# A change to a kernel

A Trainium2 kernel in raw Bass. Each change is traced through the code before it is run; then its result is given, and at the end why.

## The inputs

From the reference program:

~~~python
D_MODEL = 1024
BATCH = 1
SEQ = 512
DEPTH = 1
GLA_HEADS = 4
GLA_DK_HEAD = 64
GLA_DV_HEAD = 128
GLA_DK = GLA_HEADS * GLA_DK_HEAD
GLA_DV = GLA_HEADS * GLA_DV_HEAD
GLA_GATE_RANK = 16
GLA_GATE_TAU = 16.0
GLA_CHUNK = 64
SWA_Q_HEADS = 8
SWA_KV_HEADS = 2
SWA_HEAD_DIM = 64
SWA_WINDOW = 128
SWA_BLOCK = 128
SWA_Q_DIM = SWA_Q_HEADS * SWA_HEAD_DIM
SWA_KV_DIM = SWA_KV_HEADS * SWA_HEAD_DIM
POOL_GROUPS = 4
POOL_GROUP_DIM = 128
POOL_DIM = POOL_GROUPS * POOL_GROUP_DIM
POOL_WINDOWS = (2, 4, 8, 16)
N_BRANCHES = 3
D_FF = 2816
CONV_WIDTH = 3
RMS_EPS = 1e-6
SPLIT_SIZES = (GLA_DK, GLA_DK, GLA_DV, GLA_GATE_RANK, GLA_DV,
               SWA_Q_DIM, SWA_KV_DIM, SWA_KV_DIM,
               POOL_DIM,
               N_BRANCHES * D_MODEL)
N_IN = sum(SPLIT_SIZES)
SPLIT_POINTS = tuple(int(v) for v in np.cumsum(SPLIT_SIZES)[:-1])
DEPTH_2 = 2
CHUNK = 64
QBLOCK = 128
N_A = DEPTH_2 // 2
N_B = DEPTH_2 - N_A
FOX_HEADS = 16
FOX_HEAD_DIM = 64
MLA_HEADS = 16
CONV_W = 3
def setup_inputs(seed=0):
    out = dict(first_inputs(seed))
    for name, value in second_inputs(seed + 1).items():
        if name != "x":
            out[name + "_2"] = value
    return out
def setup_inputs(seed=0):
    import zlib
    import numpy as np
    out = dict(_drawn_inputs(seed))
    spreads = {}
    factors = {'gla_b_gate': 2.723,
     'swa_sinks': 6.131,
     'ffn_conv_b': 6.574,
     'fox_norm_2': 8.0,
     'kv_in_norm_2': 8.0,
     'kv_norm_2': 8.0,
     'mla_norm_2': 8.0,
     'q_norm_2': 8.0,
     'ffn_norm_2': 7.84,
     'ffn_conv_b_2': 8.0,
     'final_norm_2': 2.839}
    for name, (base, spread) in spreads.items():
        noise = np.random.default_rng([zlib.crc32(name.encode()), seed]).standard_normal(out[name].shape)
        drawn = base * np.exp(spread * noise) if base else spread * noise
        out[name] = __import__('jax').numpy.asarray(drawn.astype(out[name].dtype))
    for name, factor in factors.items():
        out[name] = (out[name] * factor).astype(out[name].dtype)
    return out
~~~

## The kernel

This version passes the check below. Parts that the changes do not touch are left out, as marked.

~~~python
from contextlib import ExitStack
import numpy as np
import concourse.bass as bass
from concourse import mybir
ALU = mybir.AluOpType
ACT = mybir.ActivationFunctionType
AX = mybir.AxisListType
F32 = mybir.dt.float32
F32R = mybir.dt.float32r
BF16 = mybir.dt.bfloat16
U8 = mybir.dt.uint8
P = 128
T = 512
NT = T // P
D = 1024
KD = D // P
FF = 2816
KF = FF // P
# ... lines 19 to 21 left out
SLOT = BLOCKS * P
RING = 4
# ... lines 24 to 33 left out
POOL, SWA, GLA = 2, 1, 0
def merge_order():
    first = [("g", POOL, 0), ("g", POOL, 1), ("y", POOL, 0), ("y", POOL, 1), ("g", POOL, 2), ("g", POOL, 3),
# ... lines 37 to 50 left out
ARENA = 112 * 1024
ROWS = ((1, 384, 128), (2, 0, 256), (1, 0, 384), (0, 0, 512))
BANK_START = (False, True, True, True)
BY_BANK = ((3,), (2, 0), (1,))
COLS = ((0, 0, 512), (1, 0, 384), (2, 0, 256), (1, 384, 128))
# ... lines 56 to 60 left out
def linear_plan():
    chunks = []
    def add(*parts):
        col, out = 0, []
        for group, matrix, first, blocks in parts:
# ... lines 66 to 69 left out
    def whole(group, blocks=KD):
        for first in range(0, blocks, BLOCKS):
# ... lines 72 to 83 left out
    for first in range(0, KD, 2):
# ... lines 85 to 96 left out
    for half in range(2):
# ... lines 98 to 129 left out
    for first in range(0, MLA_H, BLOCKS):
# ... lines 131 to 136 left out
CHUNK_PARTS, PARTS, DONE, FREED = [], {}, {}, []
_n = 0
for _chunk in linear_plan():
    for _group, _, _first, _blocks, _col in _chunk:
# ... lines 141 to 148 left out
    bank, prior, last, turn = {}, {}, {}, 0
# ... lines 150 to 157 left out
        last[b] = DRAIN[group]
    return bank, prior
BANK, PRIOR = bank_table()
# ... lines 161 to 174 left out
NCONST = _at
def on_chip_model(nc, xT, weights, params, consts, masks16, masks8, gate_up, pool_w, rope, resets, outT):
    with ExitStack() as ctx:
        def sem(name):
            return ctx.enter_context(nc.semaphore(name))
# ... lines 180 to 192 left out
        WHI = low("WHI", [P, RING, SLOT], F32R)
        raw_at = low.at
        WLO = low("WLO", [P, RING, SLOT], F32R)
        RAW = nc.alloc_sbuf_tensor_at("RAW", [P, RING, SLOT], F32, offset=raw_at)
        arena = low.at
        keep = Region(arena + ARENA)
        X = keep("X", [P, KD, T])
        PAR = keep("PAR", [P, NPARAM])
        CON = keep("CON", [P, NCONST])
        M16 = keep("M16", [P, 5 * P], BF16)
        poolw_at = keep.at
        POOLW = keep("POOLW", [P, 4, P])
        RSTD = keep("RSTD", [P, T])
        sumsq_at = keep.at
# ... lines 207 to 212 stand in the diff
        RS = keep("RS", [P, 2, NT])
        mix = Region(arena)
        ft_at = mix.at
        FT = mix("FT", [P, 18, T])
        GV = mix("GV", [P, NT, 512])
        SV = mix("SV", [P, NT, P])
        M8 = mix("M8", [P, 7 * P], U8)
        MX = mix("MX", [P, 8])
        NMX = mix("NMX", [P, 8])
        DS = mix("DS", [P, 8])
        ES = mix("ES", [P, 8])
        SSUM = mix("SSUM", [P, 8])
        DEN = mix("DEN", [P, 8])
        F_LOW, F_K, F_Q, F_SK, F_SQ, F_PU, F_R = 0, 1, 3, 5, 6, 10, 14
# ... lines 227 to 236 left out
        SALL = tmp("SALL", [P, 2, NCHUNK, P])
        GUP = tmp("GUP", [P, 2 * P])
# ... lines 239 to 268 left out
        SP = over("SP", [P, 8, 2 * P], tmp_at + 16 * T * 4)
# ... lines 270 to 274 left out
        ACTH = ffn("ACTH", [P, KF, T], F32R)
        ACTL = ffn("ACTL", [P, KF, T], F32R)
# ... lines 277 to 280 left out
        QA = fox("QA", [P, 2, 2, 2, T], F32R)
# ... lines 282 to 290 left out
        VST = fox("VST", [P, 2, NT, P])
# ... lines 292 to 317 left out
        RSTDK = over("RSTDK", [P, T], poolw_at)
# ... lines 319 to 329 left out
        ACTL2_PARTS = [over("ACTL20", [P, 2 * KD, T], hh_at, F32R),
                       over("ACTL21", [P, KF - 2 * KD, T], arena + (2 * KD + KF) * T * 4, F32R)]
        def as_tiles(*tensors):
            return [t[:, j, :] for t in tensors for j in range(t.shape[1])]
        H = (as_tiles(HH), as_tiles(HL))
        H_OF = {"mla": (as_tiles(HMH), as_tiles(HML)), "ffnpre2": (as_tiles(HUH), as_tiles(HUL))}
        ACTS = [(as_tiles(ACTH), as_tiles(ACTL))] * 2 + [(as_tiles(ACTH2), as_tiles(*ACTL2_PARTS))]
        assert max(r.at for r in (mix, tmp, ffn, fox, mla)) <= arena + ARENA
        ps = ctx.enter_context(nc.psum_tensor("ps", [P, 8, T], F32))
        par_in, w_in, x_in = sem("par_in"), [sem(f"w_in{s}") for s in range(RING)], [sem(f"x_in{n}") for n in range(KD // 2)]
        const_in = sem("const_in")
        w_hi, w_lo = sem("w_hi"), sem("w_lo")
        lin_done, drained = sem("lin_done"), sem("drained")
        h_hi, h_lo, sq_done, sumsq, cleared = sem("h_hi"), sem("h_lo"), sem("sq_done"), sem("sumsq"), sem("cleared")
        stat_done, ln_done, rstd_done, x_done = sem("stat_done"), sem("ln_done"), sem("rstd_done"), sem("x_done")
        col_done, col_read = sem("col_done"), sem("col_read")
        g_l, g_z, g_act, g_dve = sem("g_l"), sem("g_z"), sem("g_act"), sem("g_dve")
        g_ex, g_dec, g_lev, g_s, g_sel = sem("g_ex"), sem("g_dec"), sem("g_lev"), sem("g_s"), sem("g_sel")
        g_kd, g_kt, g_kdt, g_ds, g_st, g_qe = (sem(n) for n in ("g_kd", "g_kt", "g_kdt", "g_ds", "g_st", "g_qe"))
        g_o, g_sq, g_ss, g_ln, g_rg, g_silu, g_r, g_hi = (
            sem(n) for n in ("g_o", "g_sq", "g_ss", "g_ln", "g_rg", "g_silu", "g_r", "g_hi"))
        s_s, s_m, s_e, s_p, s_t, s_turned, s_o, s_hi, s_y, s_dve = (
            sem(n) for n in ("s_s", "s_m", "s_e", "s_p", "s_t", "s_turned", "s_o", "s_hi", "s_y", "s_dve"))
        p_dve, p_d, p_o, p_hi, p_y = (sem(n) for n in ("p_dve", "p_d", "p_o", "p_hi", "p_y"))
        gated, mer_dve, merged, merged_tiles = (sem(n) for n in ("gated", "mer_dve", "merged", "merged_tiles"))
        tap, conv_done, act_done, ffn_dve, acts = (sem(n) for n in ("tap", "conv_done", "act_done", "ffn_dve", "acts"))
        post_dve = sem("post_dve")
        a_s, a_m, a_e, a_p, a_t, a_pt, a_o, a_hi, a_rs = (
            sem(n) for n in ("a_s", "a_m", "a_e", "a_p", "a_t", "a_pt", "a_o", "a_hi", "a_rs"))
        f_act, f_dve, f_qk, f_v, f_y = (sem(n) for n in ("f_act", "f_dve", "f_qk", "f_v", "f_y"))
        fq_hi, fk_hi, f_cum = (sem(n) for n in ("fq_hi", "fk_hi", "f_cum"))
        m_rot, m_dve, lat_hi, lat_done, m_y, cs_in = (
            sem(n) for n in ("m_rot", "m_dve", "lat_hi", "lat_done", "m_y", "cs_in"))
# ... lines 363 to 368 stand in the diff
                [("mixpre", 8, 8), ("mixpost", 8, 0), ("ffnpre0", 8, 8), ("ffnpost", 8, 0), ("fox", 8, 8),
                 ("ffnpre1", 8, 8), ("kvin", 8, 8), ("kvn", 2, 0), ("mla", 0, 8), ("qn", 6, 0), ("ffnpre2", 8, 8),
                 ("final", 8, 0)]):
            SQ_AT[site], HH_AT[site] = n_sq, n_hh
            n_sq, n_hh = n_sq + squares, n_hh + tiles
        for k, site in enumerate(["mixpre", "mixpost", "ffnpre0", "ffnpost", "fox", "ffnpre1", "kvin", "kvn", "qn",
                                  "ffnpre2", "final"]):
            STAT_AT[site] = k
        SITES = list(STAT_AT)
        def par(name, at=0, n=1):
            return PAR[:, bass.ds(PARAM[name] + at, n)]
        def con(name, n=1, at=0):
            return CON[:, CONST[name] + at:CONST[name] + at + n]
# ... lines 382 to 387 stand in the diff
            def __init__(self, eng, s, start=0):
                self.eng, self.s, self.n = eng, s, start
            def __call__(self, ins):
                self.n = self.n + 1
                ins.then_inc(self.s, 1)
                self.eng.wait_ge(self.s, self.n)
        block = ctx.enter_context(nc.Block())
        @block.sync
        def _(sp):
            def fetch(c):
                slot, cols = c % RING, chunk_cols(c)
                sp.dma_start(RAW[:, slot, 0:cols],
                             weights[c:c + 1, :, 0:cols].rearrange("a p n -> (a p) n")).then_inc(w_in[slot], 16)
            sp.dma_start(PAR[:, 0:PARAM["conv0"]], params[:, 0:PARAM["conv0"]]).then_inc(par_in, 16)
            for n in range(KD // 2):
                sp.dma_start(X[:, 2 * n:2 * n + 2, :], xT[:, 2 * n:2 * n + 2, :]).then_inc(x_in[n], 16)
                fetch(n)
            sp.dma_start(CON[:, :], consts).then_inc(const_in, 16)
            sp.dma_start(M16F[:, :], masks16).then_inc(const_in, 16)
            sp.dma_start(M8F[:, :], masks8).then_inc(const_in, 16)
            sp.dma_start(GUP[0:16, :], gate_up).then_inc(const_in, 16)
            sp.dma_start(RESET[:, :], resets).then_inc(const_in, 16)
            sp.dma_start(PAR[:, PARAM["conv0"]:NPARAM], params[:, PARAM["conv0"]:NPARAM]).then_inc(const_in, 16)
            sp.dma_start(POOLW[:, :, :], pool_w).then_inc(const_in, 16)
            for c in range(RING, CHUNKS):
                sp.wait_ge(lin_done, FREED[c - RING])
                fetch(c)
# ... lines 415 to 423 stand in the diff
            for c in range(CHUNKS):
                slot, cols = c % RING, chunk_cols(c)
                pool.wait_ge(w_hi, c + 1)
                pool.tensor_tensor(WLO[:, slot, 0:cols], RAW[:, slot, 0:cols],
                                   WHI[:, slot, 0:cols].bitcast(F32), ALU.subtract).then_inc(w_lo, 1)
        @block.tensor
        def _(pe):
            def split_mm(out, wh, wl, hh, hl, first, last):
                pe.matmul(out, wh, hh, start=first, stop=False)
                pe.matmul(out, wh, hl, start=False, stop=False)
                return pe.matmul(out, wl, hh, start=False, stop=last)
            def chunk_ready(c):
                pe.wait_ge(w_lo, c + 1)
            def bank_free(name):
                if PRIOR[name]:
                    pe.wait_ge(drained, PRIOR[name])
            def part(name, at, hi, lo, ready=None, tiles=None):
                c, first, blocks, col = PARTS[name][at]
                begin, end = tiles or (first, first + blocks)
                if begin == 0:
                    bank_free(name)
                chunk_ready(c)
                slot, last = c % RING, at == len(PARTS[name]) - 1
                for k in range(begin, end):
                    n = k - first
                    w = slice(col + n * P, col + (n + 1) * P)
                    if ready:
                        pe.wait_ge(ready[0], ready[1] + k + 1)
                    mm = split_mm(ps[:, BANK[name], :], WHI[:, slot, w], WLO[:, slot, w], hi[k], lo[k],
                                  k == 0, last and n == blocks - 1)
                if end == first + blocks:
                    mm.then_inc(lin_done, 1)
# ... lines 456 to 458 left out
            def token_part(name, at, width, hi, lo, last, rows, ready=None):
                if at == 0:
                    bank_free(name)
                c, first, blocks, col = PARTS[name][at]
                chunk_ready(c)
                slot, per = c % RING, width // P
                for n, r in enumerate(rows):
                    o, q = ps[:, BANK[name], n * width:(n + 1) * width], slice(r * P, (r + 1) * P)
                    for m in range(blocks // per):
# ... lines 468 to 472 left out
                        mm = pe.matmul(o, hi[k][:, q], WLO[:, slot, w], start=False, stop=k == last - 1)
                mm.then_inc(lin_done, 1)
            def stats(site, n):
                pe.wait_ge(sumsq, SQ_AT[site] + n + 2)
                pe.matmul(ps[:, 7, :], ones, SUMSQ[:, :], start=True, stop=True).then_inc(stat_done, 1)
# ... lines 478 to 484 left out
            def by_token_scale(site):
                pe.wait_ge(rstd_done, STAT_AT[site] + 1)
                for n in range(NT):
                    mm = pe.matmul(ps[:, 7, n:n + 1], RSTD[0:1, n * P:(n + 1) * P], CON[0:1, CONST["ones"]:CONST["ones"] + 1],
                                   start=True, stop=True)
                mm.then_inc(col_done, 1)
            def gla_scores(level):
                if level:
                    pe.wait_ge(g_lev, level)
                for pair in range(2):
                    if level:
                        pe.wait_ge(g_sel, 4 * (level - 1) + 2 * pair + 2)
                    for n in range(pair * 2, pair * 2 + 2):
                        for a in range(2):
                            for v in range(2):
# ... lines 500 to 506 left out
                                mm = pe.matmul(ps[:, 2 + 2 * v + pair, col:col + P], k_, q_, start=True, stop=True)
                    mm.then_inc(g_s, 1)
            def gla_turn_keys():
# ... lines 510 to 512 left out
                for n in range(NT):
                    for a in range(2):
                        mm = pe.transpose(ps[:, 2 + n // 2, n % 2 * 256 + a * P:n % 2 * 256 + (a + 1) * P],
                                          KT[:, a * T + n * P:a * T + (n + 1) * P], ident)
                mm.then_inc(g_kt, 1)
            def gla_states():
                pe.wait_ge(g_kdt, 2)
                for c in range(NCHUNK - 1):
                    rows, n = slice(c % 2 * 64, c % 2 * 64 + 64), c // 2
                    for h in range(GLA_H):
                        mm = pe.matmul(ps[h % 2 * 64:h % 2 * 64 + 64, 2 + 2 * (h // 2) + c % 2, c // 2 * P:(c // 2 + 1) * P],
# ... lines 524 to 526 left out
            def gla_outputs():
                pe.wait_ge(g_st, 2 * (NCHUNK - 1))
                pe.wait_ge(g_qe, 1)
                for h in range(GLA_H):
                    rows, a = slice(h % 2 * 64, h % 2 * 64 + 64), h // 2
                    for n in range(NT):
                        pe.matmul(ps[:, 2 + h, n * P:(n + 1) * P], GV[:, n, h * P:(h + 1) * P], ATT[:, h % 2 * 2 + n // 2, n % 2 * 2 + a, :],
                                  start=True, stop=False)
                        for c in (2 * n, 2 * n + 1):
                            if c:
                                mm = pe.matmul(ps[:, 2 + h, c * 64:(c + 1) * 64], SALL[rows, a, c, :],
# ... lines 538 to 550 left out
            def swa_scores(n):
# ... lines 552 to 558 left out
                for h in (0, 4, 1, 5, 2, 6, 3, 7):
# ... lines 560 to 562 left out
                    mm = pe.matmul(ps[:, 2 + h // 2, h % 2 * 256 + (2 - keys) * P:h % 2 * 256 + 256],
# ... lines 564 to 567 left out
            def swa_turn(n):
                pe.wait_ge(s_p, n + 1)
                for b in range(0 if n else 1, 2):
                    for v in range(2):
                        for g in range(4):
                            mm = pe.transpose(ps[:, 2 + 2 * b + v, g * P:(g + 1) * P],
                                              SP[:, SWA_G * v + g, b * P:(b + 1) * P], ident)
                mm.then_inc(s_t, 1)
            def swa_weigh(n):
                pe.wait_ge(s_turned, 4 * n + 4)
                pe.wait_ge(s_y, n) if n else pe.wait_ge(g_ln, GLA_H)
                for b in range(0 if n else 1, 2):
                    for v in range(2):
                        mm = pe.matmul(ps[v * 64:v * 64 + 64, 6, :], SV[:, n - 1 + b, v * 64:v * 64 + 64],
# ... lines 582 to 602 left out
            for a in range(2):
                mm = pe.matmul(ps[:, 2 + a, :], GUP[0:16, a * P:(a + 1) * P], FT[0:16, F_LOW, :], start=True, stop=True)
# ... lines 605 to 685 left out
            stats("mixpost", 8)
            def ffn(f):
                site = f"ffnpre{f}"
                h = H_OF.get(site, H)
                if f == 0:
                    for at in range(4):
                        for name in UP0_HEAD:
                            part(name, at, *h, by_tile(site))
                    stats(site, 8)
                for q in range(0 if f else 2, KF):
                    group(f"gate{f}.{q}", *h, by_tile(site) if q == 0 else None)
# ... lines 697 to 703 stand in the diff
            def causal_scores(B, pairs, full):
                for tiles in BY_BANK:
                    for i in tiles:
                        bank, col, length = ROWS[i]
                        own = ps[:, B + bank, col + i * P:col + (i + 1) * P]
                        for m, (q_, k_) in enumerate(pairs):
                            pe.matmul(ps[:, B + bank, col:col + length], q_[:, i * P:(i + 1) * P], k_[:, 0:length],
                                      start=m == 0, stop=False)
                        mm = pe.matmul(own, M16[:, 0:P], M16[:, full * P:(full + 1) * P], start=False, stop=True)
                    mm.then_inc(a_s, 1)
            def turn(n, B, probs):
                pe.wait_ge(a_p, n + 1)
                for bank, tiles in ((0, (0,)), (1, (1, 3)), (2, (2,))):
                    for j in tiles:
                        _, col, _ = COLS[j]
                        for i in range(j, NT):
                            rb, rc, _ = ROWS[i]
                            at = rb * T + rc + j * P
                            mm = pe.transpose(ps[:, B + bank, col + (i - j) * P:col + (i - j + 1) * P],
                                              probs[:, at:at + P], ident)
                    mm.then_inc(a_t, 1)
            def weigh(n, out, turned, values):
                pe.wait_ge(a_pt, n * 3 + 3)
                for j in range(NT):
                    bank, col, length = COLS[j]
                    mm = pe.matmul(out[:, j * P:T], values(j), turned[:, bank * T + col:bank * T + col + length],
                                   start=j == 0, stop=j == NT - 1)
                mm.then_inc(a_o, 1)
            for half in range(2):
# ... lines 733 to 739 left out
            def fox_scores(p, h):
                B, r = 2 + 3 * h, p % 2
                for i in (3, 2, 0, 1):
                    bank, col, _ = ROWS[i]
                    pe.matmul(ps[:, B + bank, col + i * P:col + (i + 1) * P], M16[:, 0:P], M16[:, 2 * P:3 * P],
                              start=BANK_START[i], stop=False, skip_group_check=True)
                for tiles in BY_BANK:
                    for i in tiles:
                        bank, col, length = ROWS[i]
                        for m in range(2):
                            mm = pe.matmul(ps[:, B + bank, col:col + length], QA[:, r, h, m, i * P:(i + 1) * P],
                                           KA[:, r, h, m, 0:length], start=False, stop=m == 1, skip_group_check=True)
                    mm.then_inc(a_s, 1)
            def fox_pair(p, r):
# ... lines 754 to 773 left out
                for j in range(NT):
                    bank, col, length = COLS[j]
                    for h in range(2):
                        half = slice(64 * h, 64 * h + 64)
                        mm = pe.matmul(ps[half, 7, j * P:T], VST[:, r, j, half],
                                       FPT[:, h, bank * T + col:bank * T + col + length],
                                       start=j == 0, stop=j == NT - 1)
                mm.then_inc(a_o, 2)
# ... lines 782 to 800 left out
            for n in range(NT):
                mm = pe.matmul(ps[:, 7, n:n + 1], RSTDK[0:1, n * P:(n + 1) * P],
                               CON[0:1, CONST["ones"]:CONST["ones"] + 1], start=True, stop=True)
            mm.then_inc(col_done, 1)
            for j in range(3, QLORA_K):
                group(f"dq.{j}", *H_OF["mla"])
            def mla_scores(n):
# ... lines 808 to 810 left out
                for i in (3, 2, 0, 1):
                    bank, col, _ = ROWS[i]
# ... lines 813 to 816 left out
                for tiles in BY_BANK:
                    for i in tiles:
                        bank, col, length = ROWS[i]
                        for m, (q_, k_) in enumerate(products):
                            mm = pe.matmul(ps[:, 2 + 3 * odd + bank, col:col + length], q_[:, i * P:(i + 1) * P],
                                           k_[:, 0:length], start=False, stop=m == len(products) - 1,
                                           skip_group_check=True)
                    mm.then_inc(a_s, 1)
# ... lines 825 to 866 left out
            stats("qn", 6)
            group("qr.0", *CQ_, (lat_done, LORA_K))
            group("qn.0", *CQ_)
            group("qn.1", *CQ_)
            for p in range(MLA_H // 2 - 1):
                mla_pair(p)
            last_pair(MLA_H // 2 - 1)
# ... lines 874 to 880 stand in the diff
            def casts(last):
                for c in range(cast[0], min(last + 1, CHUNKS)):
                    slot, cols = c % RING, chunk_cols(c)
                    act.wait_ge(w_in[slot], 16 * (c // RING + 1))
                    act.activation(WHI[:, slot, 0:cols], RAW[:, slot, 0:cols], ACT.Copy).then_inc(w_hi, 1)
                cast[0] = max(cast[0], last + 1)
            def apart():
# ... lines 888 to 890 left out
            def root(site, n, target):
                at = STAT_AT[site]
                act.wait_ge(stat_done, at + 1)
                act.activation(target[:, :], ps[:, 7, :], ACT.Ln, bias=con("eps"), scale=1.0 / n).then_inc(ln_done, 1)
                act.wait_ge(ln_done, at + 1)
                act.activation(target[:, :], target[:, :], ACT.Exp, scale=-0.5).then_inc(rstd_done, 1)
            def square(j, slot, source, site):
                act.wait_ge(sumsq, j + (SQ_AT[site] + 1))
                apart()
                act.activation(SQ[:, slot, :], source, ACT.Square).then_inc(sq_done, 1)
            def h_tile(j, slot, gain, site, squares=True):
                apart()
                act.activation(H_OF.get(site, H)[0][j], tile(X, j), ACT.Copy, scale=par(gain, j)).then_inc(h_hi, 1)
                if squares:
                    square(j, slot, tile(X, j), site)
            def each_tile(body, n=KD):
                for i in range(0, n // 2):
                    for k in range(2):
                        body(i * 2 + k, k)
            act.wait_ge(cleared, 1)
            act.activation(RSTD[:, 0:1], SUMSQ[:, 0:1], ACT.Square).then_inc(warm, 1)
# ... lines 912 to 922 left out
            def gla_level(level):
                act.wait_ge(g_ex, level)
                act.activation(EX[:, :], EX[:, :], ACT.Exp).then_inc(g_dec, 1)
# ... lines 926 to 929 left out
            act.activation(GL[:, :], GL[:, :], ACT.Exp, scale=-1.0).then_inc(g_act, 1)
            act.wait_ge(g_act, 2)
            act.activation(GL[:, :], GL[:, :], ACT.Ln, bias=con("one")).then_inc(g_act, 1)
# ... lines 933 to 945 left out
            act.activation(EBL[:, :, :], BC[:, :].rearrange("p (a c s) -> p a c s", a=2, s=GLA_CHUNK)[:, :, :, GLA_CHUNK - 1],
                           ACT.Exp).then_inc(g_act, 1)
# ... lines 948 to 950 left out
            act.activation(EX[:, :], BC[:, :], ACT.Exp).then_inc(g_dec, 1)
            casts(chunk_of("r1"))
            def pool_hi(g):
                act.wait_ge(p_o, g + 1)
                act.activation(YPH[:, g, :], ps[:, 7, :], ACT.Copy, scale=par("pscale", g)).then_inc(p_hi, 1)
# ... lines 956 to 994 left out
            def swa_exp(n):
                act.wait_ge(s_m, 2 * n + 2)
                for h in range(8):
                    act.activation(SP[:, h, :], ps[:, 2 + h // 2, h % 2 * 256:(h % 2 + 1) * 256], ACT.Exp,
                                   bias=NMX[:, h:h + 1], accum_out=SSUM[:, h:h + 1])
                act.activation(ES[:, :], DS[:, :], ACT.Exp).then_inc(s_e, 1)
# ... lines 1001 to 1035 left out
            casts(chunk_of("y1.2") + RING - 1)
            for j in range(3, KD):
                gate(*((SWA, j + 2) if j < 6 else (GLA, j - 6)))
                casts(chunk_of(f"y1.{j}") + RING - 1)
            for j in range(6):
                gate(GLA, j + 2)
                casts(chunk_of(f"y0.{j}") + RING - 1)
# ... lines 1043 to 1046 left out
            root("mixpost", D, RSTD)
            casts(chunk_of("gate0.0"))
            each_tile(lambda j, k: (act.wait_ge(x_done, j + 1), h_tile(j, k, "ffnpre0", "ffnpre0")))
            casts(chunk_of("gate0.2"))
            root("ffnpre0", D, RSTD)
            def ffn(f, down_body):
                func = ACT.Gelu_apprx_tanh if f == 0 else ACT.Silu
                for q in range(KF):
                    act.wait_ge(acts, q + (KF * f + 1))
                    for m, name in enumerate((f"gate{f}.{q}", f"val{f}.{q}")):
                        at = q * 8 + 4 * m
                        casts(chunk_of(name) + 3)
                        product(name)
                        apart()
                        act.activation(CV[:, m, :], U[:, m, 2:2 + T], ACT.Identity, bias=par(f"conv{f}", at + 3),
# ... lines 1062 to 1068 stand in the diff
            ffn(0, lambda j: square(j, j % 2, tile(FB, j), "ffnpost"))
            root("ffnpost", D, RSTD)
            casts(chunk_of("fv0.0"))
            each_tile(lambda j, k: (act.wait_ge(x_done, j + (KD + 1)), h_tile(j, k, "fox", "fox")))
            casts(chunk_of("foxf"))
            root("fox", D, RSTD)
            def softmax_exp(n, r, B, probs):
                for b, tiles in enumerate(BY_BANK):
                    act.wait_ge(a_m, n * 3 + (b + 1))
                    for i in tiles:
                        bank, col, length = ROWS[i]
                        last = act.activation(probs[:, bank * T + col:bank * T + col + length],
                                              ps[:, B + bank, col:col + length], ACT.Exp, bias=NM[:, r, i:i + 1],
                                              accum_out=SUM[:, r, i:i + 1])
                    last.then_inc(a_e, 1)
            def copy_turned(n, B, turned):
                for b, length in enumerate((T, T, 2 * P)):
# ... lines 1086 to 1091 left out
            act.activation(FZ[:, 1, :], FZ[:, 1, :], ACT.Exp, scale=-1.0).then_inc(f_act, 1)
            act.wait_ge(f_act, 2)
            act.activation(FZ[:, 1, :], FZ[:, 1, :], ACT.Ln, bias=con("one")).then_inc(f_act, 1)
# ... lines 1095 to 1098 left out
            def query_parts(p):
                product(f"fq.{p}")
                for h in range(2):
                    half = slice(64 * h, 64 * h + 64)
# ... lines 1103 to 1105 left out
            def key_parts(p):
                product(f"fk.{p}")
                for h in range(2):
                    half = slice(64 * h, 64 * h + 64)
# ... lines 1110 to 1145 left out
            for j in range(LORA_K):
                product(f"ckv{j}")
                act.activation(LH[:, j, :], CKV[:, j, :], ACT.Copy, scale=par("kvn", j)).then_inc(lat_hi, 1)
# ... lines 1149 to 1151 left out
            for j in range(QLORA_K):
                casts(chunk_of(f"dq.{j}") + 3)
                product(f"dq.{j}")
                act.activation(CQH[:, j, :], CQ[:, j, :], ACT.Copy, scale=par("qn", j)).then_inc(lat_hi, 1)
# ... lines 1156 to 1163 left out
            def rotated_hi(p):
                act.wait_ge(m_rot, p + 2)
                for h in range(2):
                    half = slice(64 * h, 64 * h + 64)
# ... lines 1168 to 1177 left out
            def mla_pair(p):
# ... lines 1179 to 1188 left out
                casts(chunk_of(f"kn.{b + 2}") + RING)
# ... lines 1190 to 1192 left out
                casts(chunk_of(f"qn.{b + 2}") + RING)
                mla_out(b)
            def last_pair(p):
# ... lines 1196 to 1198 left out
                casts(chunk_of(f"mv{p}.0") + RING)
                mla_turned(a)
                casts(chunk_of("mlao.0", 0) + RING)
                mla_out(a)
                casts(chunk_of("mlao.1", 0) + RING)
# ... lines 1204 to 1212 left out
            casts(chunk_of("qn.1") + 3)
            for p in range(MLA_H // 2 - 1):
                mla_pair(p)
            last_pair(MLA_H // 2 - 1)
            for j in range(KD):
                casts(chunk_of(f"mlao.{j}") + 3)
                product(f"mlao.{j}")
# ... lines 1220 to 1226 stand in the diff
            dve.sem_inc(acts, 1)
            dve.sem_inc(f_y, 1)
            dve.sem_inc(m_y, 2)
            clears = [0]
            def mul(out, a, b):
                return dve.tensor_tensor(out, a, b, ALU.mult)
            def stt(out, a, scalar, b, op0, op1):
                return dve.scalar_tensor_tensor(out, a, scalar, b, op0, op1)
            def clear_sum(site):
                if STAT_AT[site]:
                    dve.wait_ge(stat_done, STAT_AT[site])
                dve.memset(SUMSQ[:, :], 0.0).then_inc(cleared, 1)
                dve.wait_ge(cleared, STAT_AT[site] + 1)
            def add_square(j, slot, site):
                dve.wait_ge(sq_done, j + (SQ_AT[site] + 1))
                dve.wait_ge(sumsq, j + (SQ_AT[site] + 2))
                dve.tensor_tensor(SUMSQ[:, :], SUMSQ[:, :], SQ[:, slot, :], ALU.add).then_inc(sumsq, 1)
            def lo_tile(j, gain, site):
                dve.wait_ge(h_hi, j + (HH_AT[site] + 1))
                hi, lo = H_OF.get(site, H)
                stt(lo[j], tile(X, j), par(gain, j), hi[j].bitcast(F32), ALU.mult, ALU.subtract).then_inc(h_lo, 1)
            def scale_known(site):
                dve.wait_ge(rstd_done, STAT_AT[site] + 1)
            def each_tile(body, n=KD):
                for i in range(0, n // 2):
                    for k in range(2):
                        body(i * 2 + k, k)
# ... lines 1254 to 1265 left out
            def drain(name, out, factor=None):
                dve.wait_ge(lin_done, DONE[name])
                if factor is None:
                    mul(out, ps[:, BANK[name], :], RSTD[:, :]).then_inc(drained, 1)
                else:
                    stt(out, ps[:, BANK[name], :], factor, RSTD[:, :], ALU.mult, ALU.mult).then_inc(drained, 1)
            def drain_rows(name, out, r, rcol):
                dve.wait_ge(lin_done, DONE[name])
                dve.tensor_scalar(out, ps[:, BANK[name], :], rcol[:, r:r + 1], None, ALU.mult).then_inc(drained, 1)
# ... lines 1275 to 1365 left out
            for c in range(NCHUNK - 1):
                for a in range(2):
                    add = ps[:, 2 + 2 * a + c % 2, c // 2 * P:(c // 2 + 1) * P]
# ... lines 1369 to 1454 left out
            def swa_max(n):
# ... lines 1456 to 1458 left out
                dve.tensor_scalar(NMX[:, :], MX[:, :], -1.0, None, ALU.mult).then_inc(s_m, 1)
                dve.tensor_tensor(DS[:, :], par("sink", 0, 8), MX[:, :], ALU.subtract).then_inc(s_m, 1)
# ... lines 1461 to 1504 left out
            def ffn(f):
                dve.memset(U[:, :, 0:2], 0.0)
                scale_known(f"ffnpre{f}")
                steps = Steps(dve, ffn_dve, KF * 5 * f)
                for q in range(KF):
                    for m, name in enumerate((f"gate{f}.{q}", f"val{f}.{q}")):
                        drain(name, U[:, m, 2:2 + T])
                    for m in range(2):
                        dve.wait_ge(tap, q * 2 + (2 * KF * f + m + 1))
                        at = q * 8 + 4 * m
                        steps(stt(CV[:, m, :], U[:, m, 1:1 + T], par(f"conv{f}", at + 1), CV[:, m, :],
                                  ALU.mult, ALU.add))
                        last = stt(CV[:, m, :], U[:, m, 0:T], par(f"conv{f}", at), CV[:, m, :], ALU.mult, ALU.add)
# ... lines 1518 to 1521 left out
                    dve.wait_ge(act_done, q + (KF * f + 1))
                    steps(mul(CV[:, 1, :], CV[:, 0, :], CV[:, 1, :]))
                    hi, lo = ACTS[f]
                    steps(dve.tensor_scalar(hi[q], CV[:, 1, :], 1.0, None, ALU.mult))
                    dve.tensor_tensor(lo[q], CV[:, 1, :], hi[q].bitcast(F32), ALU.subtract).then_inc(acts, 1)
            def post_norm(site, nxt, done):
                scale_known(site)
                clear_sum(nxt)
                gain = {"mixpost": "mixpost", "ffnpost": "ffnpost"}[site]
                for i in range(0, KD // 2):
                    for k in range(2):
                        j = i * 2 + k
                        stt(tile(FB, j), tile(FB, j), par(gain, j), RSTD[:, :], ALU.mult, ALU.mult).then_inc(post_dve, 1)
                        dve.wait_ge(post_dve, j + (done + 1))
                        dve.tensor_tensor(tile(X, j), tile(X, j), tile(FB, j), ALU.add).then_inc(x_done, 1)
                    for k in range(2):
# ... lines 1538 to 1546 stand in the diff
                    if gain:
                        lo_tile(j, gain, site)
                    add_square(j, j % 2, site)
            def into_fb(stage, site):
                clear_sum(site)
                for j in range(KD):
                    name = f"{stage}.{j}"
                    dve.wait_ge(lin_done, DONE[name])
                    dve.tensor_scalar(tile(FB, j), ps[:, BANK[name], :], 1.0, None, ALU.mult).then_inc(drained, 1)
# ... lines 1556 to 1561 left out
            def row_maxima(n, r, B):
                for b, tiles in enumerate(BY_BANK):
                    dve.wait_ge(a_s, n * 3 + (b + 1))
                    for i in tiles:
                        bank, col, length = ROWS[i]
                        last = dve.tensor_reduce(NM[:, r, i:i + 1], ps[:, B + bank, col:col + length], AX.X, ALU.max,
                                                 negate=True)
                    last.then_inc(a_m, 1)
            def normalise(n, r, probs):
# ... lines 1571 to 1573 left out
                for i in range(NT):
                    bank, col, length = ROWS[i]
                    at = probs[:, bank * T + col:bank * T + col + length]
                    last = dve.tensor_scalar(at, at, RS[:, r, i:i + 1], None, ALU.mult)
# ... lines 1578 to 1584 left out
            dve.tensor_scalar(FZ[:, 0, :], FZ[:, 0, :], par("bfox"), None, ALU.add).then_inc(f_dve, 1)
# ... lines 1586 to 1601 left out
            HALVES = (slice(0, 64), slice(64, 128))
# ... lines 1603 to 1613 left out
            def key_rest(p):
# ... lines 1615 to 1617 left out
                for own, other, h in ((*HALVES, 0), (*HALVES[::-1], 1)):
                    last = dve.tensor_tensor(KA[own, p % 2, h, 1, :], KFULL[own, :],
# ... lines 1620 to 1701 left out
            def drain_k(n):
                name = f"kn.{n}"
                dve.wait_ge(lin_done, DONE[name])
                mul(KNF[:, n % 2, :], ps[:, BANK[name], :], RSTDK[:, :]).then_inc(drained, 1)
# ... lines 1706 to 1708 left out
            def drain_values(p, half):
                rows = (2 * half, 2 * half + 2)
                drain_by_token(f"mv{p}.{half}", MV[:, rows[0]:rows[1], :], rows, 2 * P, RCOL)
# ... lines 1712 to 1716 left out
            def rotated(p):
                dve.tensor_tensor(RT[:, :], TURNED[:, :], RT[:, :], ALU.add).then_inc(m_rot, 1)
# ... lines 1719 to 1751 left out
            scale_known("kvn")
            drain_k(0)
            drain_k(1)
            scale_known("qn")
# ... lines 1756 to 1766 left out
                mla_pair(p)
            last = MLA_H // 2 - 1
            mla_softmax(last)
            drain_values(last, 0)
            drain_values(last, 1)
            head_out(2 * last)
# ... lines 1773 to 1782 stand in the diff
def weight_chunks(i):
    w_in = i["w_in"][0]
    r = np.arange
    at = np.cumsum([0, 256, 256, 512, 16, 512, 512, 128, 128, 512, 3072])
    q, k, v, low, gate_r, sq, sk, sv, pu, gates = at[:10]
    m = {}
    def put(name, w, start, width=P):
        m[name] = groups_of(w, start + r(width))
    low_w = np.zeros((D, P), np.float32)
# ... lines 1792 to 1807 left out
    for j in range(KD):
        for b in range(3):
            put(f"g{b}.{j}", w_in, gates + b * D + j * P)
# ... lines 1811 to 1824 left out
    for first in range(0, P, FOX_H):
        gate[:, first:first + FOX_H] = fox[:, 3 * D:3 * D + FOX_H]
    put("foxf", gate, 0)
    for half in range(2):
# ... lines 1829 to 1843 left out
        for _, matrix, first, blocks, col in parts:
# ... lines 1845 to 1858 left out
    for first in range(0, P, FOX_H):
# ... lines 1860 to 1866 left out
def constants():
    con = np.zeros((P, NCONST), np.float32)
# ... lines 1869 to 1897 left out
def kernel(**inputs):
# ... lines 1899 to 1901 left out
    con, masks16, masks8, rope, resets = constants()
# ... lines 1903 to 1915 left out
    out = nc.dram_tensor("outT", (P, KD, T), F32, kind="ExternalOutput").ap()
# ... lines 1917 to 1920 left out
~~~

## The check

Each version is built for the chip and then run in the instruction-level simulator with its race detector on. The run must end, and the outputs must be finite and agree with the reference within bounds. A version can fail by a data race, a semaphore race, a deadlock, NaN or inf, wrong values, a read of memory that it has not written, or a refusal by the build. The simulator fills memory that was never written with NaN and refuses most reads of bytes that still belong to an earlier tile. The race detector takes semaphore waits and drains, with what follows from them, as order. Queue order serves between TensorE's matmuls and transposes, except in the row-tile case below; on another engine it does not order a compute instruction's write after an earlier compute instruction's read, whatever the distance. It also counts as data races, when nothing orders them, two engines on one PSUM bank and 32-partition quadrant, reads included; two matmuls from different row tiles of one tiling mode into one bank and quadrant; and two Pool instructions in which different Q7 cores both read or both write the same 16 partitions, the cores being counted from each operand's start partition. A wait on an engine's compute instruction covers its earlier compute instructions. Most reads of SBUF or PSUM bytes last written under another tensor's name are refused, padding included.

## Change 1, to the kernel above

~~~diff
--- before.py
+++ after.py
@@ -207,6 +207,7 @@
         SUMSQ = keep("SUMSQ", [P, T])
         sq_at = keep.at
         SQ = keep("SQ", [P, 2, T])
+        WARM = keep("WARM", [P, 1])
         RCOL = keep("RCOL", [P, NT])
         NM = keep("NM", [P, 2, NT])
         SUM = keep("SUM", [P, 2, NT])
@@ -363,6 +364,8 @@
         q_hi, k_hi, kr_hi, rope_hi, head_ready = (sem(n) for n in ("q_hi", "k_hi", "kr_hi", "rope_hi", "head_ready"))
         waited, warm = sem("waited"), sem("warm")
         out_done, out_ready = sem("out_done"), sem("out_ready")
+        half_done, half_x, half_sq, half_sum, half_ln, half_rstd, last_table = (
+            sem(n) for n in ("half_done", "half_x", "half_sq", "half_sum", "half_ln", "half_rstd", "last_table"))
         SQ_AT, HH_AT, STAT_AT = {}, {}, {}
         n_sq = n_hh = 0
         for k, (site, squares, tiles) in enumerate(
@@ -382,6 +385,8 @@
         ident, ones = con("ident", P), con("ones", P)
         def tile(t, j):
             return t[:, bass.ds(j, 1), :].rearrange("p a n -> p (a n)")
+        TOKEN_HALVES = (slice(0, T // 2), slice(T // 2, T))
+        LAST_BANK, HALF_SUM = (BANK[f"down2.{KD - 1}"], 5), (7, 6)
         def chunk_cols(c):
             return max(col + blocks * P for _, _, _, blocks, col in CHUNK_PARTS[c])
         class Steps:
@@ -415,9 +420,10 @@
                 if c == chunk_of("kr"):
                     sp.wait_ge(drained, DRAIN["down1.7"])
                     sp.dma_start(CS[:, :, :], rope).then_inc(cs_in, 16)
-            for j in range(KD):
-                sp.wait_ge(out_ready, j + 1)
-                sp.dma_start(outT[:, j, :], X[:, j, :]).then_inc(out_done, 16)
+            for n, half in enumerate(TOKEN_HALVES):
+                for j in range(0, KD, 2):
+                    sp.wait_ge(out_ready, n * KD + j + 2)
+                    sp.dma_start(outT[:, j:j + 2, half], X[:, j:j + 2, half]).then_inc(out_done, 16)
             sp.wait_ge(out_done, 16 * KD)
         @block.gpsimd
         def _(pool):
@@ -697,7 +703,7 @@
                     if q == 0:
                         stats(site, 8)
                     group(f"val{f}.{q}", *h)
-                for j in range(KD):
+                for j in range(KD if f < 2 else KD - 1):
                     group(f"down{f}.{j}", *ACTS[f], (acts, 1 + KF * f) if j == 0 else None)
             ffn(0)
             stats("ffnpost", 8)
@@ -874,7 +880,21 @@
             for j in range(2, KD):
                 group(f"mlao.{j}", *MO_)
             ffn(2)
-            stats("final", 8)
+            last, (hi, lo) = f"down2.{KD - 1}", ACTS[2]
+            bank_free(last)
+            for n, half in enumerate(TOKEN_HALVES):
+                for c, first, blocks, _ in PARTS[last]:
+                    chunk_ready(c)
+                    for k in range(first, first + blocks):
+                        w = slice((k - first) * P, (k - first + 1) * P)
+                        mm = split_mm(ps[:, LAST_BANK[n], half], WHI[:, c % RING, w], WLO[:, c % RING, w],
+                                      hi[k][:, half], lo[k][:, half], k == 0, k == KF - 1)
+                mm.then_inc(half_done, 1)
+            pe.wait_ge(sumsq, SQ_AT["final"] + KD + 1)
+            for n, half in enumerate(TOKEN_HALVES):
+                pe.matmul(ps[:, HALF_SUM[n], half], ones, SUMSQ[:, half], start=True, stop=False)
+                pe.wait_ge(half_sq, n + 1)
+                pe.matmul(ps[:, HALF_SUM[n], half], ones, SQ[:, 1, half], start=False, stop=True).then_inc(half_sum, 1)
         @block.scalar
         def _(act):
             cast = [0]
@@ -1062,7 +1082,7 @@
                                        scale=par(f"conv{f}", at + 2)).then_inc(tap, 1)
                     act.wait_ge(conv_done, q + (KF * f + 1))
                     act.activation(CV[:, 0, :], CV[:, 0, :], func).then_inc(act_done, 1)
-                for j in range(KD):
+                for j in range(KD if f < 2 else KD - 1):
                     casts(chunk_of(f"down{f}.{j}") + 3)
                     product(f"down{f}.{j}")
                     down_body(j)
@@ -1220,7 +1240,17 @@
                 h_tile(j, j % 2, "ffnpre2", "ffnpre2")
             root("ffnpre2", D, RSTD)
             ffn(2, lambda j: square(j, j % 2, tile(X, j), "final"))
-            root("final", D, RSTD)
+            act.wait_ge(sumsq, SQ_AT["final"] + KD - 1)
+            for n, half in enumerate(TOKEN_HALVES):
+                act.wait_ge(half_x, n + 1)
+                act.activation(SQ[:, 1, half], X[:, KD - 1, half], ACT.Square).then_inc(half_sq, 1)
+                act.wait_ge(half_sum, n + 1)
+                act.activation(RSTD[:, half], ps[:, HALF_SUM[n], half], ACT.Ln, bias=con("eps"), scale=1.0 / D).then_inc(half_ln, 1)
+                act.wait_ge(half_ln, n + 1)
+                act.activation(RSTD[:, half], RSTD[:, half], ACT.Exp, scale=-0.5).then_inc(half_rstd, 1)
+                if n == 0:
+                    act.activation(WARM[:, :], con("one"), ACT.Ln).then_inc(last_table, 1)
+            act.wait_ge(last_table, 1)
         @block.vector
         def _(dve):
             dve.sem_inc(sumsq, 2)
@@ -1538,9 +1568,9 @@
                         j = i * 2 + k
                         lo_tile(j, nxt, nxt)
                         add_square(j, k, nxt)
-            def into_x(stage, site, gain):
+            def into_x(stage, site, gain, tiles=KD):
                 clear_sum(site)
-                for j in range(KD):
+                for j in range(tiles):
                     name = f"{stage}.{j}"
                     dve.wait_ge(lin_done, DONE[name])
                     dve.tensor_tensor(tile(X, j), tile(X, j), ps[:, BANK[name], :], ALU.add).then_inc(drained, 1)
@@ -1773,10 +1803,16 @@
             head_out(2 * last + 1)
             into_x("mlao", "ffnpre2", "ffnpre2")
             ffn(2)
-            into_x("down2", "final", None)
-            scale_known("final")
-            each_tile(lambda j, k: stt(tile(X, j), tile(X, j), par("final", j), RSTD[:, :], ALU.mult, ALU.mult
-                                       ).then_inc(out_ready, 1))
+            into_x("down2", "final", None, KD - 1)
+            for n, half in enumerate(TOKEN_HALVES):
+                dve.wait_ge(half_done, n + 1)
+                dve.tensor_tensor(X[:, KD - 1, half], X[:, KD - 1, half], ps[:, LAST_BANK[n], half], ALU.add
+                                  ).then_inc(half_x, 1)
+                dve.wait_ge(half_x, n + 1)
+                dve.wait_ge(half_rstd, n + 1)
+                for j in range(KD):
+                    stt(X[:, j, half], X[:, j, half], par("final", j), RSTD[:, half], ALU.mult, ALU.mult
+                        ).then_inc(out_ready, 1)
 def groups_of(w, cols):
     w = w[:, cols]
     return w.reshape(w.shape[0] // P, P, w.shape[1]).transpose(1, 0, 2).reshape(P, -1)
~~~

### Trace

1. Hunks in order.
- `WARM` [P,1] goes into the `keep` region after `SQ`.
- Seven new semaphores: `half_done`, `half_x`, `half_sq`, `half_sum`, `half_ln`, `half_rstd`, `last_table`.
- `TOKEN_HALVES` (0:256, 256:512), `LAST_BANK` (BANK of down2.7, 5), `HALF_SUM` (7, 6).
- Sync: output goes as 8 DMAs of two tiles by one half.
- PE: `ffn(2)` stops at down2.6. down2.7 is written out by half, then the sum of squares by half in banks 7 and 6.
- ACT: the down loop ends at j=6. Square, Ln, Exp by half, plus a `WARM` Ln.
- DVE: `into_x` takes 7 tiles, then add and scaling by half.

2. Output counts. DVE increments `out_ready` 8 times per half. Sync waits for 2, 4, 6, 8, then 10, 12, 14, 16; the last equals the total of 16. Eight DMAs give `out_done` 128, and the wait is `16 * KD` = 128. Each DMA reads [P,2,256] of X against the same shape of `outT`. DVE scaling of half 1 writes columns 256:512 while DMAs read 0:256, so the bytes are disjoint.

3. `sumsq` arithmetic, with S = SQ_AT["final"]. `dve.sem_inc(sumsq, 2)` makes the value S+2 at the start of the site. `add_square(j)` raises it to S+j+3, so j=6 leaves S+9. PE waits `SQ_AT["final"] + KD + 1` = S+9: reachable, and it means seven tiles are summed. ACT waits `SQ_AT["final"] + KD - 1` = S+7, which holds already after j=4.

4. Can ACT then overwrite `SQ[:, 1, 0:256]` while `add_square(5)` still reads slot 1? The old `square(7)` would wait for S+8, so the printed `sumsq` wait is one short. The next line is `act.wait_ge(half_x, n + 1)`, incremented by a DVE instruction issued after `add_square(5)` and `add_square(6)`. By the check's rule a wait on a compute instruction covers the earlier compute instructions of its engine. The slot's WAR is closed by `half_x`, and so is the WAW with ACT's own `square(5)`, since DVE waited on its `sq_done`.

5. Dependency cycle for n=0. PE issues 66 matmuls for half 0, raises `half_done` to 1, issues 66 for half 1, raises it to 2, with no wait on DVE's new work between. DVE adds half 0, `half_x` = 1, waits `half_rstd` 1. ACT squares, `half_sq` = 1. PE sums into bank 7, `half_sum` = 1. ACT does Ln, `half_ln` = 1, Exp, `half_rstd` = 1. DVE scales eight tiles, then n=1: `half_done` 2, add, `half_x` 2; ACT `half_sq` 2; PE `half_sum` 2; `half_rstd` 2. Every wait has a producer ahead of it, each semaphore has one incrementing engine, and no new one is cleared.

6. Weight ring. Does down2.7 fit in four slots, since the code reads its chunks twice and gives no `lin_done`? `SLOT` is BLOCKS*128, and the value of BLOCKS is left out. UP0_HEAD aside, full groups step by BLOCKS; with 8, the 22 blocks make chunks of 8, 8, 6, three of them. Sync's last fetch, c = CHUNKS-1, waits for FREED[CHUNKS-5], which is then a down2.6 chunk and still gets its increment. All three remain resident for the second pass. The new slice ignores the column offset, which is right when each chunk holds a single part; the `whole` body is left out.

7. Casts. With j=7 gone from ACT's loop, who casts the last chunks? The last call is `casts(chunk_of("down2.6") + 3)`. If `chunk_of` gave the first chunk, this would reach only the first of down2.7 and PE would hang at `chunk_ready`. The definition is left out. Other calls write `chunk_of("mlao.0", 0)` with an explicit 0 beside `chunk_of("mlao.{j}")`, which indicates that the default is the last part. Then last + 3 = CHUNKS-1 and all are cast. That reading closes it, but not by a printed definition.

8. Banks. Half 0 is read by DVE from BANK["down2.7"] while PE writes bank 5. The Trainium skill (PSUM page) calls two engines on one bank and quadrant a collision, so the two banks must differ, and bank 5 must be free. `bank_free(last)` waits for the drain of the prior user of down2.7's bank. The table is left out; in the attention phases banks 2 to 7 carry scores while groups such as kn and qn run, which points to groups rotating in banks 0 and 1. If so, bank 5's last readers were attention work, long before `ffn(2)`'s waits. Had down groups rotated over 5, its undrained product could be hit; no printed line shows that.

9. Banks 7 and 6. Bank 7 was last read by ACT in `root("ffnpre2")`; PE's `sumsq` wait follows DVE's `scale_known`, which waited on the Exp after it. Bank 6 is covered by that same wait, including any down2.6 drain. In n=0 ACT reads 7 after `half_sum` 1, while PE goes to 6. Each bank holds one open group, `start=True` then `stop=True`, over the same 256 columns; a `start` clears that bank's bits only, per the same PSUM page, so no other live partial sum is lost.

10. X and RSTD. ACT writes `RSTD[:, half]` after `half_x`, which covers DVE's last ffn drains through RSTD. Ln to Exp in place is guarded by `half_ln`. DVE's scaling reads RSTD after `half_rstd`, which also covers ACT's read of X tile 7. Tiles 0 to 6 were read by squares whose `sq_done` DVE awaited. X tile 7's add is awaited by DVE itself through `half_x`. Half 1 uses separate columns.

11. Removed counts. `drained` no longer rises for down2.7, `stat_done` and `rstd_done` not for "final". Printed waiters on them are gone: `root`, `scale_known("final")` and `product("down2.7")`. `clear_sum("final")` needs STAT_AT of 10, provided by the ten earlier sites.

12. `WARM` takes 4 bytes, is written once and is never read; its input `con("one")` was loaded at the start. `last_table` is incremented once and awaited once. The tensors after it merely shift. Values: the sum is seven tiles in SUMSQ plus tile 7's square in `SQ[:, 1]`, scaled by 1/D, the same quantity as before.

13. Forecast. The printed lines are consistent. The riskiest new access is ACT's square into SQ slot 1, closed by `half_x`. The residual risk lies in unprinted definitions: `chunk_of`'s default and the bank rotation. Evidence in the calls favours both. A pass is expected.

Verdict before the run: it passes the check (chance of passing: 80 in 100).

### Result

The version passed the check.

## Why change 1 passed

A near version failed with a data race:

~~~text
RaceCondition: Single-core race (core 0)
READ(X_54) without proper synchronization with prior op WRITE(X_54) which is DVE instruction #1707, but this READ is only synchronized with DVE instructions through #1706. The current op is SDMA packets on HWDGE queue of SP (qSPDynamicHW) engines 0,1,2,3,4,5,6,7,8,9,10,11,12,13,14,15 (#390 on engine 0).
Prior Instruction I-19042 : DVE TensorTensor wait:S[half_done]>=2 out=[dt.float32@X_54_set+3648:[[4096, 128], [1, 64]]] in=[dt.float32@X_54_set+3648:[[4096, 128], [1, 64]], dt.float32@ps_set+2624:[[4096, 128], [1, 64]]] op=AluOpType.add  update:S[half_x]++1
[cut]
~~~

From that version to this one:

~~~diff
--- before.py
+++ after.py
@@ -386,5 +386,5 @@
         def tile(t, j):
             return t[:, bass.ds(j, 1), :].rearrange("p a n -> p (a n)")
-        HALVES = (slice(0, T // 2), slice(T // 2, T))
+        TOKEN_HALVES = (slice(0, T // 2), slice(T // 2, T))
         LAST_BANK, HALF_SUM = (BANK[f"down2.{KD - 1}"], 5), (7, 6)
         def chunk_cols(c):
@@ -421,5 +421,5 @@
                     sp.wait_ge(drained, DRAIN["down1.7"])
                     sp.dma_start(CS[:, :, :], rope).then_inc(cs_in, 16)
-            for n, half in enumerate(HALVES):
+            for n, half in enumerate(TOKEN_HALVES):
                 for j in range(0, KD, 2):
                     sp.wait_ge(out_ready, n * KD + j + 2)
@@ -883,5 +883,5 @@
             last, (hi, lo) = f"down2.{KD - 1}", ACTS[2]
             bank_free(last)
-            for n, half in enumerate(HALVES):
+            for n, half in enumerate(TOKEN_HALVES):
                 for c, first, blocks, _ in PARTS[last]:
                     chunk_ready(c)
@@ -892,5 +892,5 @@
                 mm.then_inc(half_done, 1)
             pe.wait_ge(sumsq, SQ_AT["final"] + KD + 1)
-            for n, half in enumerate(HALVES):
+            for n, half in enumerate(TOKEN_HALVES):
                 pe.matmul(ps[:, HALF_SUM[n], half], ones, SUMSQ[:, half], start=True, stop=False)
                 pe.wait_ge(half_sq, n + 1)
@@ -1242,5 +1242,5 @@
             ffn(2, lambda j: square(j, j % 2, tile(X, j), "final"))
             act.wait_ge(sumsq, SQ_AT["final"] + KD - 1)
-            for n, half in enumerate(HALVES):
+            for n, half in enumerate(TOKEN_HALVES):
                 act.wait_ge(half_x, n + 1)
                 act.activation(SQ[:, 1, half], X[:, KD - 1, half], ACT.Square).then_inc(half_sq, 1)
@@ -1805,5 +1805,5 @@
             ffn(2)
             into_x("down2", "final", None, KD - 1)
-            for n, half in enumerate(HALVES):
+            for n, half in enumerate(TOKEN_HALVES):
                 dve.wait_ge(half_done, n + 1)
                 dve.tensor_tensor(X[:, KD - 1, half], X[:, KD - 1, half], ps[:, LAST_BANK[n], half], ALU.add
~~~

The change could most easily have broken in a name. The DVE function already binds `HALVES = (slice(0, 64), slice(64, 128))` for its 64-wide head slices. In the near version the new token halves were also called `HALVES`. Sync, PE and ACT got 0:256 and 256:512, but DVE's loop got 0:64 and 64:128.

The message shows this. The DVE add that waits for `half_done` >= 2 writes X at 3648 = 7*512 + 64, 64 elements, and reads ps at 2624 = 5*512 + 64. Those are columns 64:128 of tile 7 and of bank 5, not columns 256:512. The SP DMA is synchronized only through DVE #1706. That is likely the n = 0 DMA of tiles 6 and 7, whose columns 0:256 include 64:128. It waits for `out_ready` 8, the eighth scaling of the first pass, and #1707 is the next add.

With `TOKEN_HALVES`, which no printed line in the DVE function rebinds, the second add writes 256:512, disjoint from the first DMAs. The deciding rule comes from the code: an assignment inside a Python function hides the outer name. The message supplies the race. Columns 128:512 of tile 7 would also have stayed without their add and every tile's without scaling.

On a chip. No chip run of this version is shown, and a pass in the simulator leaves that open.

The trace in hindsight. The pass was forecast, resting on steps 2 to 5, 9 and 10, whose counts hold: `sumsq` reaches S+9, `out_ready` reaches 16, `out_done` 128. The name was not examined: steps 2 and 10 take DVE's halves as 0:256 and 256:512 without checking what the DVE function binds, although `HALVES = (slice(0, 64), slice(64, 128))` is printed. Steps 6, 7 and 8 rested on left-out lines: BLOCKS and the column offset, `chunk_of`, and the bank table. The pass settles for the simulator that the last chunks are cast and that bank 5 is usable; the message also shows the second half's add reading bank 5.

To carry over. When a change adds a shared name used in several engine functions of a raw kernel, check each function for its own assignment to that name, since a local one gives that engine other slices than its partners.
